# A change to a kernel

A Trainium2 kernel in raw Bass. Each change is traced through the code before it is run; then its result is given, and at the end why.

## The inputs

From the reference program:

~~~python
D_MODEL = 1024
BATCH = 1
SEQ = 256
DEPTH = 2
GRID_W = 64
CTX_LEN = 256
N_MIXERS = 2
EXPAND = 2
D_INNER = EXPAND * D_MODEL
HG_HEAD_DIM = 128
HG_HEADS = D_INNER // HG_HEAD_DIM
HG_CHUNK = 32
N_HG_LAYERS = (DEPTH + 1) // 2
MLA_NOPE_DIM = 128
MLA_ROPE_DIM = 64
MLA_V_DIM = 128
MLA_HEADS = D_INNER // MLA_V_DIM
MLA_Q_RANK = D_MODEL // 4
MLA_KV_RANK = D_MODEL // 8
MLA_SCALE = (MLA_NOPE_DIM + MLA_ROPE_DIM) ** -0.5
N_MLA_LAYERS = DEPTH // 2
ROPE_THETA = 10000.0
ROPE_AXIS_DIM = MLA_ROPE_DIM // 2
Q_BLOCK = 128
NORM_EPS = 1e-6
N_Q_HEADS = 8
N_KV_HEADS = 2
HEAD_DIM = 64
Q_PER_KV = N_Q_HEADS // N_KV_HEADS
ATTN_WIDTH = N_Q_HEADS * HEAD_DIM
KV_WIDTH = N_KV_HEADS * HEAD_DIM
WINDOW = 128
BLOCK = 128
ROPE_BASE = 10000.0
POOL_GROUPS = 4
POOL_GROUP_DIM = 64
POOL_WIDTH = POOL_GROUPS * POOL_GROUP_DIM
POOL_WINDOWS = (2, 4, 8, 16)
FOURIER_GROUPS = 4
FOURIER_GROUP_DIM = 64
FOURIER_WIDTH = FOURIER_GROUPS * FOURIER_GROUP_DIM
N_BRANCHES = 3
D_FF = 2816
def setup_inputs(seed=0):
    out = dict(first_inputs(seed))
    for name, value in second_inputs(seed + 1).items():
        if name != "x":
            out[name + "_2"] = value
    return out
def setup_inputs(seed=0):
    import zlib
    import numpy as np
    out = dict(_drawn_inputs(seed))
    spreads = {}
    factors = {'mla_qa_norm': 2.774,
     'ctx_2': 4.292,
     'norm_mix_2': 8.0,
     'norm_ffn_2': 8.0,
     'attn_sink_2': 8.0,
     'pool_scale_2': 8.0}
    for name, (base, spread) in spreads.items():
        noise = np.random.default_rng([zlib.crc32(name.encode()), seed]).standard_normal(out[name].shape)
        drawn = base * np.exp(spread * noise) if base else spread * noise
        out[name] = __import__('jax').numpy.asarray(drawn.astype(out[name].dtype))
    for name, factor in factors.items():
        out[name] = (out[name] * factor).astype(out[name].dtype)
    return out
~~~

## The kernel

This version passes the check below. Parts that the changes do not touch are left out, as marked.

~~~python
import concourse.bass as bass
from concourse import mybir
from contextlib import ExitStack, contextmanager
import numpy as np
D = 1024
KT = D // 128
CTX = 256
LAT = 256
T = CTX + LAT
NG = T // 128
EPS = 1e-6
HG_HEADS = 16
PAIRS = HG_HEADS // 2
PC = 2 * T
UNITS = PC // 128
LEVELS = 7
# ... lines 17 to 33 left out
class Steps:
    def __init__(self, eng, sem):
        self.eng, self.sem, self.n = eng, sem, 0
# ... lines 37 to 41 left out
    def link(self, ins):
        self.mark(ins)
        self.settle()
    @contextmanager
    def loop(self, first, end, per):
        base = self.n
        with self.eng.Fori(first, end) as i:
            self.n = base + (i - first) * per
            yield i
            if self.max_of(self.n) != base + (end - 1 - first) * per + per:
                raise ValueError(f"a turn links {self.max_of(self.n) - base - (end - 1 - first) * per} steps")
        self.n = base + (end - first) * per
# ... lines 54 to 56 left out
class Ring:
# ... lines 58 to 60 left out
        self.stages, self.count, self.loads = {}, 0, [0] * len(loaded)
        self.last = []
    def stage(self, name, slots, words, turns, parts, first_slot=0, at=0, total=None, turned=0, order=None):
# ... lines 64 to 69 left out
        self.stages[name] = dict(slots=slots, words=words, turns=turns, parts=parts, first=self.count, first_slot=first_slot, at=at,
# ... lines 71 to 80 left out
    def slot(self, name, j):
        s = self.stages[name]
        return self.mem[:, s["at"] + j * s["words"]:s["at"] + (j + 1) * s["words"]]
    def place(self, name, n):
        s = self.stages[name]
        return s["order"][n % s["slots"]], n // s["slots"]
    def wait_loaded(self, eng, name, j, turn):
        s = self.stages[name]
        eng.wait_ge(self.loaded[s["first_slot"] + j], s["loads"][j] + 16 * s["parts"][j] * (turn + 1))
    def fill(self, sp, name, copies, between=None):
        s = self.stages[name]
        def turn_of(t, first):
            for j in range(s["slots"]):
                need = s["need"][j] if first else s["first"] + s["slots"] * (t - 1) + j + 1
                if not first or need:
                    wait_apart(sp, self.used, need)
                for dst, src in copies(j, t):
                    sp.dma_start(dst, src).then_inc(self.loaded[s["first_slot"] + j], 16)
        if s["total"] < s["slots"] * s["turns"] or s["order"] != list(range(s["slots"])):
            for n in range(s["total"]):
                t, j = n // s["slots"], s["order"][n % s["slots"]]
                if t or s["need"][j]:
                    sp.wait_ge(self.used, s["first"] + n - s["slots"] + 1 if t else s["need"][j])
                for dst, src in copies(j, n):
                    sp.dma_start(dst, src).then_inc(self.loaded[s["first_slot"] + j], 16)
            return
        if between is not None:
            for n in range(s["total"]):
                t, j = divmod(n, s["slots"])
                between(n)
                if t or s["need"][j]:
                    sp.wait_ge(self.used, s["first"] + n - s["slots"] + 1 if t else s["need"][j])
                for dst, src in copies(j, t):
                    sp.dma_start(dst, src).then_inc(self.loaded[s["first_slot"] + j], 16)
            between(s["total"])
            return
        turn_of(0, True)
        if s["turns"] > 1:
            with sp.Fori(1, s["turns"]) as t:
                turn_of(t, False)
def build(nc, w, const, out):
    F32, I32 = mybir.dt.float32, mybir.dt.int32
    ALU, ACT, AX = mybir.AluOpType, mybir.ActivationFunctionType, mybir.AxisListType.X
    V, S, PE = nc.vector, nc.scalar, nc.tensor
    ctx = ExitStack()
    with ctx:
        def sb(name, words, dt=F32):
            return ctx.enter_context(nc.sbuf_tensor(name, [128, words], dt))[:, :]
        def sem(name):
            return ctx.enter_context(nc.semaphore(name))
        ps = ctx.enter_context(nc.psum_tensor("ps", [128, 8, 512], F32))[:, :, :]
# ... lines 132 to 134 left out
        xT = sb("xT", KT * T).rearrange("p (k t) -> p k t", k=KT)
        T_hg = xT.rearrange("p k t -> p (k t)").rearrange("p (s k t) -> p s k t", s=4, k=4)
        x_apart = nc.dram_tensor("x_apart", (128, KT * T), F32, kind="Internal").ap()
        hT = sb("hT", KT * T).rearrange("p (k t) -> p k t", k=KT)
# ... lines 139 to 156 left out
        class Place:
            def __init__(self, at=0):
                self.at = at
            def __call__(self, words):
                a, self.at = self.at, self.at + words
                if self.at > ARENA:
                    raise ValueError(f"the arena is {self.at - ARENA} words short")
# ... lines 164 to 166 left out
        v_in = [at(128) for _ in range(6)]
# ... lines 168 to 173 left out
        v_st = at(NG * 256).rearrange("p (g c) -> p g c", g=NG)
        sg = at(2 * T).rearrange("p (b t) -> p b t", b=2)
# ... lines 176 to 178 left out
        v_w = at(NG * 256).rearrange("p (g c) -> p g c", g=NG)
        kT_flat = at(2 * PC)
        kTw = kT_flat.rearrange("p (d u k) -> p d u k", d=2, u=UNITS)
        St_flat = at(2 * 2 * 3 * 128)
# ... lines 183 to 188 stand in the diff
        hg_rt, hg_rs = root, rstd
        hg_end = at.at
        at = Place()
        ozm = at(MLA_HEADS * LAT).rearrange("p (h t) -> p h t", h=MLA_HEADS)
# ... lines 193 to 265 left out
        strips_used = sem("strips_used")
# ... lines 267 to 280 left out
        proj_full, act_freed, dve_freed, sig_ready = sem("proj_full"), sem("act_freed"), sem("dve_freed"), sem("sig_ready")
# ... lines 282 to 284 left out
        kt_full, kt_free, st_full, st_ready, o_full, o_squared, ms_full, rt_ready, o_ready = (
            sem("kt_full"), sem("kt_free"), sem("st_full"), sem("st_ready"), sem("o_full"), sem("o_squared"),
# ... lines 287 to 304 left out
        sums_ready, first_sums_ready, turned_ready, p1_kept, c_ready = (
            sem("sums_ready"), sem("first_sums_ready"), sem("turned_ready"), sem("p1_kept"), sem("c_ready"))
        one_full, two_full, five_full, six_full, seven_full = (
            sem("one_full"), sem("two_full"), sem("five_full"), sem("six_full"), sem("seven_full"))
# ... lines 309 to 314 stand in the diff
        ring = Ring(ring_mem, loaded, strips_used)
        ring.stage("hg_in", 5, 2048, PAIRS, [1] * 5)
        ring.stage("hg_out", 6, 2048, 2, [1] * 6, total=8, order=[2, 3, 0, 1, 4, 5])
        ring.stage("mla_a", 2, 2048, 1, [1, 2])
# ... lines 319 to 330 left out
        norm_no = {name: n for n, (name, _) in enumerate(NORMS)}
        sq_base = {name: sum(k for _, k in NORMS[:n]) for n, (name, _) in enumerate(NORMS)}
# ... lines 333 to 335 left out
        XB = dict(hg_out=0, mla_out=16, out0=24, down0=40, out1=52, down1=68)
# ... lines 337 to 353 left out
        def norm_scalar(act, name, src, sq, n, between=lambda: None, at=0):
# ... lines 355 to 358 left out
            if name in QUARTERED:
                act.wait_ge(quarters_summed, QUARTERED.index(name) + 1)
                act.wait_ge(normed, sq_base[name])
                S.activation(root[:, at:at + n], stat(name, n), ACT.Copy).then_inc(quarters_kept, 1)
# ... lines 363 to 384 left out
        def norm_vector(dve, st, name, n, at=0):
            dve.wait_ge(root_ready, norm_no[name] + 1)
            st.link(V.reciprocal(rstd[:, at:at + n], root[:, at:at + n]))
        def modulate_coef(st, scale, gain):
            V.scalar_tensor_tensor(coef, scale, 1.0, view(gain, (1, 8), (0, 2)), ALU.add, ALU.mult).then_inc(coef_ready, 1)
# ... lines 390 to 419 left out
        def mod_keep_scalar(act, number, bank, full, count):
# ... lines 421 to 423 left out
            S.activation(mod_rows, bank[:, 0:256], ACT.Copy).then_inc(rows_kept, 1)
# ... lines 425 to 429 left out
        def mod_add_vector(dve, number, bank, dst, group, bias):
            dve.wait_ge(mod_turned, number + 1)
            V.tensor_tensor(view(dst, (4, 4), (2, 2), (1, 2), at=group * 16), view(bank, (32, 4), (128, 2), (1, 2), at=256),
                            view(vecs, (2, 4), (1, 2), (0, 2), at=group * 8 + bias), ALU.add).then_inc(mod_ready, 1)
# ... lines 434 to 481 left out
        wk = {n: w[n].rearrange("l (k p) n -> l p k n", p=128) for n in
              ("ada_w", "hg_w_in", "hg_w_out", "mla_w_in", "mla_w_qb", "mla_w_kvb", "mla_w_out", "w_mod_2", "w_in_2",
               "w_br_pool_2", "w_br_four_2", "w_out_2", "w_up_2", "w_down_2")}
        def strip(name, j, k):
            return ring.slot(name, j).rearrange("p (k n) -> p k n", k=k)
# ... lines 487 to 489 left out
        def _(sp):
# ... lines 491 to 495 left out
            hg_first = ring.stages["hg_in"]["first"]
# ... lines 497 to 503 left out
            def mod_load(i, h):
                name, l, group = mod_tiles(i, h // 2)
                k0 = h % 2 * 4
                sp.dma_start(mod0_mem if isinstance(i, int) and i == 0 else mod_mem,
                             wk[name][l][:, k0:k0 + 4, bass.ds(group * MOD_COLS, MOD_COLS)]).then_inc(mod_loaded, 16)
# ... lines 509 to 520 left out
            sp.dma_start(x_apart, xT.rearrange("p k t -> p (k t)")).then_inc(x_saved, 16)
            sp.wait_ge(vec_turned, 3)
            mod_load(0, 0)
            sp.wait_ge(strips_used, hg_first + 1)
            strip_load(1, 0)
            for h in range(1, 4):
                sp.wait_ge(strips_used, hg_first + h + 1)
# ... lines 528 to 530 left out
            def hg_turn_loads(i, last=False):
                halves_ = 4 if mod_two(i) else 2
                for h in range(4):
# ... lines 534 to 539 left out
                    if not last:
                        wait_apart(sp, strips_used, i * 5 + (hg_first + h + 1))
                        strip_load(i + 1, h)
            sp.wait_ge(strips_used, hg_first + 5)
            mod_load(1, 0)
            with sp.Fori(1, PAIRS - 2) as i:
                hg_turn_loads(i)
                wait_apart(sp, strips_used, i * 5 + (hg_first + 5))
                mod_load(i + 1, 0)
            hg_turn_loads(PAIRS - 2)
            sp.wait_ge(strips_used, (PAIRS - 2) * 5 + (hg_first + 5))
            mod_load(PAIRS - 1, 0)
            hg_turn_loads(PAIRS - 1, True)
            sp.wait_ge(strips_used, (PAIRS - 1) * 5 + (hg_first + 4))
            sp.wait_ge(x_saved, 16)
            sp.dma_start(xT.rearrange("p k t -> p (k t)"), x_apart).then_inc(x_back, 16)
            ring.fill(sp, "hg_out", lambda j, n: [(strip("hg_out", j, 16), wk["hg_w_out"][0][:, :, n * 128:n * 128 + 128])])
            mw = wk["mla_w_in"][0]
            ring.fill(sp, "mla_a", lambda j, t: [(strip("mla_a", 0, 8), mw[:, :, 0:256])] if j == 0 else
                      [(strip("mla_a", 1, 8)[:, :, 0:192], mw[:, :, 256:448]),
                       (strip("mla_a", 1, 8)[:, :, 192:256], mw[:, :, 384:448])])
            ring.fill(sp, "mla_z", lambda j, n: [(strip("mla_z", j, 8), mw[:, :, n * 256 + 448:n * 256 + 704])])
            def mla_b(j, t):
                if j == 5:
                    return [(ring.slot("mla_b", 5), const["kvbT"])]
                dst = ring.slot("mla_b", j)
                if j == 3:
                    return [(dst.rearrange("p (h c) -> p h c", h=MLA_HEADS),
                             wk["mla_w_kvb"][0][:, 0, :].rearrange("p (h c) -> p h c", h=MLA_HEADS)[:, :, 128:256])]
                qb = [wk["mla_w_qb"][0][:, k, :].rearrange("p (h c) -> p h c", h=MLA_HEADS) for k in range(2)]
# ... lines 570 to 575 left out
            ring.fill(sp, "mla_b", mla_b)
            ring.fill(sp, "mla_out", lambda j, t: [(strip("mla_out", j, 16), wk["mla_w_out"][0][:, :, bass.ds(t * 512 + j * 128, 128)])])
            def late_load(n):
                m, q = divmod(n, 4)
                if n == 0:
                    sp.wait_ge(strips_used, ring.stages["up0"]["first"] + FT)
# ... lines 582 to 584 left out
                sp.dma_start(late_w[n % 3], wk["w_mod_2"][1][:, 2 * q:2 * q + 2, LATE[m] * MOD_COLS:(LATE[m] + 1) * MOD_COLS]
# ... lines 586 to 621 left out
        def strip_used(mm):
            mm.then_inc(strips_used, 1)
# ... lines 624 to 641 left out
        def hg_first_tensor(pe):
            for q in range(4):
                if q < 3:
                    pe.wait_ge(first_loaded[q], 32)
                for idx in range(4):
                    j, m = divmod(idx, 2)
                    if q == 3 and m == 0:
                        ring.wait_loaded(pe, "hg_in", j, 0)
# ... lines 650 to 657 left out
                    if q == 3:
                        mm.then_inc(strips_used if m else proj_full, 1)
# ... lines 660 to 690 left out
        def hg_mods_tensor(pe, i, idx):
            halves_at, turns_at = mod_steps(i)
            if idx in halves_at:
# ... lines 694 to 698 left out
                elif h == 0:
                    pe.wait_ge(act_freed, 3)
# ... lines 701 to 707 left out
        def nth(i, j):
            return i * 4 + (j - 3)
        def hg_parts(j):
            wj = strip("hg_in", j, 8)
            return wj[:, 0:4, 0:128], wj[:, 4:8, 0:128], wj[:, 0:4, 128:256], wj[:, 4:8, 128:256]
        def hg_seven_tensor(pe, i, idx, between=None):
            j, second = divmod(idx, 2)
            a11, a12, a21, a22 = hg_parts(j)
            one, six = ps[:, 0, 0:256], ps[:, 0, 256:512]
            five, seven = ps[:, 1, 0:256], ps[:, 1, 256:512]
            def product(dst, left, right):
                for k in range(4):
                    mm = PE.matmul(dst, left[:, k, :], right[:, k, :], start=k == 0, stop=k == 3)
                return mm
# ... lines 722 to 734 stand in the diff
                if between is not None:
                    between()
                pe.wait_ge(one_kept, nth(i, j))
                product(one, a12, hT[:, 4:8, 0:256]).then_inc(two_full, 1)
                pe.wait_ge(seven_kept, nth(i, j))
                product(seven, a22, T_hg[:, 3])
                return
            product(five, S1_hg, T_hg[:, 0]).then_inc(five_full, 1)
            pe.wait_ge(two_kept, nth(i, j))
            pe.wait_ge(s2_ready, nth(i, j))
            product(six, a11, T_hg[:, 1]).then_inc(six_full, 1)
# ... lines 746 to 751 stand in the diff
        def hg_project_tensor(pe, i, idx):
            j, m = divmod(idx, 2)
            if m == 0:
                ring.wait_loaded(pe, "hg_in", j, i)
            n = i * 10 + idx
            first_turn = isinstance(i, int) and i == 0
            if not first_turn:
                if idx == 8:
                    pe.wait_ge(u_ready, nth(i, 3))
                else:
                    pe.wait_ge(whole_ready, nth(i, 3))
            elif idx in (6, 7):
                pe.wait_ge(act_freed, idx - 5)
            elif idx >= 8:
                pe.wait_ge(dve_freed, idx - 5)
            bank = project_bank(i, idx)
            wj = strip("hg_in", j, 8)
            if j < 4:
                for k in range(8):
                    mm = PE.matmul(bank, wj[:, k, m * 128:m * 128 + 128], hT[:, k, :], start=k == 0, stop=k == 7)
                if m == 1:
                    strip_used(mm)
                    return
                mm.then_inc(proj_full, 1)
            else:
                for g in range(2):
                    tok = (2 * m + g) * 128
                    for k in range(8):
                        mm = PE.matmul(bank[:, g * 256:g * 256 + 256], hT[:, k, tok:tok + 128], wj[:, k, :],
                                       start=k == 0, stop=k == 7)
                if m == 1:
                    strip_used(mm)
                    return
                mm.then_inc(proj_full, 1)
        def wait_projected(eng, i, idx):
            if idx % 2:
                eng.wait_ge(strips_used, ring.stages["hg_in"]["first"] + i * 5 + (idx + 1) // 2)
# ... lines 789 to 801 left out
        def hg_scores_tensor(pe, i, term):
# ... lines 803 to 806 left out
            else:
                pe.wait_ge(kc_ready, i * LEVELS + term)
# ... lines 809 to 826 left out
        def hg_turn_tensor(pe, i):
            pe.wait_ge(merged, i * LEVELS + LEVELS)
            for n in range(4):
                if n >= 2:
                    pe.wait_ge(kt_free, i * 4 + n - 1)
# ... lines 832 to 838 left out
        def hg_states_tensor(pe, i):
            pe.wait_ge(kt_free, i * 4 + 4)
# ... lines 841 to 868 left out
        def hg_core_after(pe, i, idx, diagonal=False):
# ... lines 870 to 880 left out
        def hg_close_tensor(pe, done, ready):
            def weights(n):
# ... lines 883 to 917 left out
        def mla_close_tensor(pe):
            early = MLA_HEADS - 2
            def product(t, j, k0, k1):
                for k in range(k0, k1):
                    if t == 1 and j == 1 and k == 4:
                        whole_tensor(pe, "mix0_a", CTX)
                    mm = PE.matmul(ps[:, 4 - 4 * t + j, 0:LAT], strip("mla_out", j, 16)[:, k, :], ozm[:, k, :], start=k == 0, stop=k == 15)
                return mm
# ... lines 926 to 1334 left out
        def merge_tensor(pe, l):
# ... lines 1336 to 1340 left out
            def product(s, which, left, right):
                for k in range(4):
                    mm = PE.matmul(mg_region(l, s, which, hw), left[:, k, :], right[:, k, 0:hw], start=k == 0, stop=k == 3)
                return mm
            for s in range(MS):
                t, i = divmod(s, 3)
                ring.wait_loaded(pe, name, i, t)
                a11, a12, _, a22 = mg_parts(l, s)
# ... lines 1349 to 1402 left out
        def ffn_norm_tensor(pe, l, part):
            _, lo, hi = halves(l)["_a_b".index(part) // 2]
# ... lines 1405 to 1413 left out
        def up_tensor(pe, l):
            name = f"up{l}"
            a, b, hw = up_halves(l)
            def product(f, which, left, right, ready=None):
                for k in range(4):
                    if ready:
                        ready(k)
                    mm = PE.matmul(up_region(f, which, hw), left[:, k, :], right[:, k, 0:hw], start=k == 0, stop=k == 3)
                return mm
# ... lines 1423 to 1487 left out
        def down_tensor(pe, l):
# ... lines 1489 to 1497 left out
            def first(j, k0, k1):
# ... lines 1499 to 1550 left out
        def _(pe):
# ... lines 1552 to 1570 left out
            for idx in range(4, 10):
                hg_project_tensor(pe, 0, idx)
                hg_mods_tensor(pe, 0, idx)
            pe.wait_ge(t_ready, 4)
            def hg_turn_all(i):
                for idx in range(10):
# ... lines 1577 to 1583 stand in the diff
                    hg_mods_tensor(pe, i, idx)
            with pe.Fori(1, PAIRS - 1) as i:
                hg_turn_all(i)
            hg_turn_all(PAIRS - 1)
            pe.wait_ge(act_freed, PAIRS * 6)
# ... lines 1589 to 1591 left out
            def early_out(count):
                for _ in range(count):
                    j, k = next(early)
                    if k == 0:
                        ring.wait_loaded(pe, "hg_out", *ring.place("hg_out", j))
# ... lines 1597 to 1602 left out
                    PE.matmul(ps[:, YB[j], :], strip("hg_out", ring.place("hg_out", j)[0], 16)[:, k, :], oz[:, k, :], start=k == 0, stop=False)
# ... lines 1604 to 1625 left out
        def hg_project_scalar(act, i, idx):
            wait_projected(act, i, idx)
            bank = project_bank(i, idx)
            m = idx % 2
            first_turn = isinstance(i, int) and i == 0
            if idx < 4:
                d = 1 - idx // 2
                if idx == 0 and not first_turn:
                    act.wait_ge(unpacked, i)
                    act.wait_ge(moved, i)
                S.activation(f_st[:, d, m * T:m * T + T], bank, ACT.Sigmoid)
                S.activation(k_st[:, d, m * T:m * T + T], bank, ACT.Sigmoid, scale=-1.0).then_inc(act_freed, 1)
            elif idx < 8:
                if idx >= 6:
                    act.wait_ge(dve_freed, i * 4 + idx - 5)
                S.activation(sg[:, m, :], bank, ACT.Sigmoid).then_inc(sig_ready, 1)
            else:
                S.activation(v_st[:, 2 * m:2 * m + 2, :], bank, ACT.Copy).then_inc(act_freed, 1)
# ... lines 1644 to 1646 left out
        def hg_one_scalar(act, i, j):
            act.wait_ge(one_full, nth(i, j))
            if j == 0:
                act.wait_ge(o_full, raised(i * 2 - 2))
            else:
                act.wait_ge(whole_ready, nth(i, j - 1))
            S.activation(P1_hg, ps[:, 0, 0:256], ACT.Copy).then_inc(one_kept, 1)
        def hg_seven_scalar(act, i, j):
            act.wait_ge(seven_full, nth(i, j))
            S.activation(P57_hg[:, 256:512], ps[:, 1, 256:512], ACT.Copy).then_inc(seven_kept, 1)
        def hg_two_scalar(act, i, j):
            act.wait_ge(two_full, nth(i, j))
# ... lines 1659 to 1663 left out
            S.activation(hg_part(j, 0, 256), ps[:, 0, 0:256], ACT.Copy).then_inc(two_kept, 1)
        def hg_five_scalar(act, i, j):
            act.wait_ge(five_full, nth(i, j))
            S.activation(P57_hg[:, 0:256], ps[:, 1, 0:256], ACT.Copy).then_inc(five_kept, 1)
        def hg_signed_scalar(act, i, j):
            act.wait_ge(whole_ready, nth(i, j))
            if j in (0, 3):
                S.activation(k_st[:, 1 - j // 3, :], hg_whole[j], ACT.Sigmoid, scale=-1.0).then_inc(act_freed, 1)
                act.wait_ge(act_freed, i * 6 + (2 * (j // 3) + 1))
                S.activation(hg_whole[j], hg_whole[j], ACT.Sigmoid).then_inc(act_freed, 1)
                return
            if j == 1:
                act.wait_ge(dve_freed, i * 4)
            for m in range(2):
# ... lines 1678 to 1683 stand in the diff
            else:
                act.wait_ge(merged, i * LEVELS + term - 1)
            h = 1 << (term - 1)
            S.activation(view(K_c, (2 * h, PC // (2 * h)), (h, 2), (1, h)), comb(Kw, h), ACT.Copy).then_inc(kc_ready, 1)
# ... lines 1688 to 1691 left out
        def hg_turn_scalar(act, i):
            for n in range(4):
                act.wait_ge(kt_full, i * 4 + n + 1)
                d, half = divmod(n, 2)
                S.activation(kTw[:, d, half * 4:half * 4 + 4, :], ps[:, turned_banks(i)[n % 2], :], ACT.Copy).then_inc(kt_free, 1)
# ... lines 1697 to 1705 left out
        def post_scalar(act, name, first, sq, lo):
            def src(k):
                act.wait_ge(y_kept, first[k])
                return hT[:, k, lo:lo + 256]
            norm_scalar(act, name, src, lambda k: sq[:, k, :], 256, at=lo)
        def hg_close_scalar(act):
            for j in range(4):
                wait_strip(act, "hg_out", j, 0)
                S.activation(hT[:, j, :], ps[:, YB[j], :], ACT.Copy).then_inc(y_kept, 1)
            for h in range(2):
# ... lines 1716 to 1718 left out
                for j in range(4):
                    if h == 0:
                        act.wait_ge(half_full, j + 1)
                    else:
                        wait_strip(act, "hg_out", 4 + j, 0)
                    S.activation(hT[:, 4 + j, cols], ps[:, 4 - 4 * h + j, 0:256], ACT.Copy).then_inc(y_kept, 1)
# ... lines 1725 to 1730 left out
        def mla_close_scalar(act):
            def keep(t):
                for j in range(4):
                    wait_strip(act, "mla_out", j, t)
                    S.activation(hT[:, 4 * t + j, CTX:T], ps[:, 4 - 4 * t + j, 0:LAT], ACT.Copy).then_inc(y_kept, 1)
# ... lines 1736 to 1748 left out
        def mla_scalar(act):
# ... lines 1750 to 1770 left out
            def nope_keep(p):
# ... lines 1772 to 1776 left out
                S.activation(qn[:, p % 2, :, :], ps[:, p % 2, :].rearrange("p (h t) -> p h t", h=2), ACT.Copy).then_inc(qn_kept, 1)
            def rope_keep(r):
                act.wait_ge(rope_full, r + 1)
                S.activation(qpe[:, 2 * r:2 * r + 2, :], ps[:, 4 + r % 2 * 2, :].rearrange("p (i t) -> p i t", i=2),
                             ACT.Copy).then_inc(rope_kept, 1)
            nope_keep(0)
            act.wait_ge(kvt_full, 1)
            S.activation(kvT, ps[:, 6, :].rearrange("p (g r) -> p g r", g=NG), ACT.Copy).then_inc(kvt_kept, 1)
# ... lines 1785 to 1828 left out
        def attend_scalar(act, l):
# ... lines 1830 to 1842 left out
            def heads_out(j):
                act.wait_ge(pv_full, b["pv"] + (j + 1) * (3 - l))
                S.activation(brT[:, j, CTX * l:T], ps[:, att_out(j), CTX * l:T], ACT.Copy).then_inc(pv_kept, 1)
            exps(0)
            for u, (j, g) in enumerate(units):
# ... lines 1848 to 1852 left out
                S.activation(PTb[:, 0, :], ps[:, 6, :], ACT.Copy).then_inc(pt_kept, 1)
                if u % 2 == 0:
                    act.wait_ge(pt_full, b["ptf"] + 2 * u + 2)
                    S.activation(PTb[:, 1, :], ps[:, 1, :], ACT.Copy).then_inc(k_turned, 1)
# ... lines 1857 to 1859 left out
        def branches_scalar(act, l):
            b = base(l)
            ns = 2 - l
            def four(ct):
# ... lines 1864 to 1866 left out
                S.activation(view(brT, (256, ns), (128, 2), at=(6 + ct) * T + l * 256), view(bank, (CS, ns), (128, 2)),
                             ACT.Copy).then_inc(odd_kept, 1)
# ... lines 1869 to 1874 left out
        def merge_scalar(act, l):
            n = T - CTX * l
            hw = n // 2
            for s in range(MS):
                t, i = divmod(s, 3)
                wait_strip(act, f"merge{l}", i, t)
                S.activation(P1_mg[:, 0:hw], mg_region(l, s, "P1", hw), ACT.Copy).then_inc(mg_one_kept, 1)
# ... lines 1882 to 1886 left out
        def up_scalar(act, l):
# ... lines 1888 to 1891 left out
            for f in range(FT):
                act.wait_ge(strips_used, ring.stages[f"up{l}"]["first"] + f + 1)
                S.activation(P1_up[:, 0:n // 2], up_region(f, "P1", n // 2), ACT.Copy).then_inc(p1_kept, 1)
# ... lines 1895 to 1904 left out
        def _(act):
# ... lines 1906 to 1916 left out
            def first_squares(half, n):
                cols = slice(half * 256, half * 256 + 256)
                act.wait_ge(x_copied, 4 * half + n + 1)
                S.activation(hT[:, 2 * n:2 * n + 2, cols], xT[:, 2 * n:2 * n + 2, cols], ACT.Square).then_inc(squared, 1)
            def first_quarters(half):
                act.wait_ge(quarters_summed, half + 1)
                S.activation(root[:, half * 256:half * 256 + 256], stat(("hg_pre_a", "hg_pre_b")[half], 256), ACT.Copy).then_inc(quarters_kept, 1)
# ... lines 1924 to 1939 left out
            for q in range(4):
# ... lines 1941 to 1943 left out
                S.activation(mod_rows[:, 0:128], ada_bank(q)[:, 0:128], ACT.Copy).then_inc(rows_kept, 1)
# ... lines 1945 to 1952 left out
            for idx in range(10):
                hg_mods_scalar(act, 0, idx)
                hg_project_scalar(act, 0, idx)
            def hg_turn_all(i, more=True):
# ... lines 1957 to 1963 stand in the diff
                        hg_one_scalar(act, i, j)
                        hg_seven_scalar(act, i, j)
                    if 0 < idx < LEVELS:
                        hg_keys_scalar(act, i - 1, idx + 1)
# ... lines 1968 to 1988 left out
            for term in range(2, LEVELS + 1):
# ... lines 1990 to 2023 left out
            for g, (part, lo, hi) in enumerate(halves(1)):
# ... lines 2025 to 2029 left out
                S.activation(o_out[:, g, 512:1024], ps[:, (6, 2)[g] + 1, :], ACT.Copy).then_inc(out_copied, 1)
        def hg_unpack_vector(dve, st, i):
            first = isinstance(i, int) and i == 0
            dve.wait_ge(act_freed, i * 6 + 4)
# ... lines 2034 to 2043 left out
            V.tensor_tensor(k_sum, k_st[:, 0, :], k_st[:, 1, :], ALU.add).then_inc(unpacked, 1)
        def hg_scores_vector(dve, st, i, term):
# ... lines 2046 to 2056 left out
            dve.wait_ge(kc_ready, i * LEVELS + term)
# ... lines 2058 to 2063 left out
            dve.wait_ge(merged, i * LEVELS + term)
            st.link(V.tensor_tensor(view(Tw, (PC, 2), (2 * h, n)), view(Tw, (PC, 2), (2 * h, n)),
                                    view(Tw, (PC, 2), (2 * h, n), at=h), ALU.mult))
        def hg_states_vector(dve, st, i):
            for s in range(3):
                dve.wait_ge(st_full, i * 3 + s + 1)
                for hd in range(2):
                    for d in range(2):
# ... lines 2072 to 2075 left out
                        else:
                            tot = Tw[:, d * PC + (hd * 4 + CHAIN[d][s]) * 128:][:, 0:1]
                            ins = V.scalar_tensor_tensor(dst, St[:, d, hd, s - 1, :], tot, src, ALU.mult, ALU.add)
                if s < 2:
                    st.link(ins)
                else:
                    ins.then_inc(st_ready, 1)
        def hg_turned_vector(dve):
            a, b = slice(0, 256), slice(256, 512)
            dve.wait_ge(h_ready, h_end["hg_pre"])
            dve.wait_ge(x_saved, 16)
            V.tensor_tensor(T_hg[:, 0], hT[:, 0:4, b], hT[:, 0:4, a], ALU.subtract).then_inc(t_ready, 1)
            V.tensor_tensor(T_hg[:, 2], hT[:, 4:8, b], hT[:, 0:4, b], ALU.subtract).then_inc(t_ready, 1)
            dve.wait_ge(t_ready, 2)
            V.tensor_tensor(T_hg[:, 1], hT[:, 4:8, b], T_hg[:, 0], ALU.subtract).then_inc(t_ready, 1)
            dve.wait_ge(t_ready, 3)
            V.tensor_tensor(T_hg[:, 3], hT[:, 4:8, a], T_hg[:, 1], ALU.subtract).then_inc(t_ready, 1)
# ... lines 2093 to 2100 stand in the diff
            V.tensor_tensor(hg_part(j, 0, 256), hg_part(j, 0, 256), P1_hg, ALU.add)
            dve.wait_ge(six_full, nth(i, j))
            V.tensor_tensor(P1_hg, P1_hg, ps[:, 0, 256:512], ALU.add).then_inc(u_ready, 1)
            dve.wait_ge(u_ready, nth(i, j))
            dve.wait_ge(seven_kept, nth(i, j))
            dve.wait_ge(five_kept, nth(i, j))
            st.link(V.tensor_tensor(hg_part(j, 256, 512).rearrange("p (s t) -> p s t", s=2), view(P1_hg, (0, 2), (1, 256)),
                                    P57_hg.rearrange("p (s t) -> p s t", s=2), ALU.add))
            st.mark(V.tensor_tensor(hg_part(j, 768, 256), hg_part(j, 512, 256), P57_hg[:, 0:256], ALU.add))
# ... lines 2110 to 2117 stand in the diff
        def hg_query_gate_vector(dve, i, m):
            dve.wait_ge(sig_ready, i * 4 + (m + 3))
            V.tensor_tensor(q_st[:, m * T:m * T + T], q_st[:, m * T:m * T + T], sg[:, m, :], ALU.mult).then_inc(dve_freed, 1)
        def hg_gate_vector(dve, i, idx):
# ... lines 2122 to 2125 left out
            if idx < 6:
                if idx == 4 and not first_turn:
                    dve.wait_ge(lv_full, i * 16 - 14)
                V.tensor_tensor(q_st[:, m * T:m * T + T], bank, sg[:, m, :], ALU.mult).then_inc(dve_freed, 1)
            else:
                V.tensor_tensor(view(oz, (1, T), at=(i * 2 + m) * T), bank, sg[:, m, :], ALU.mult).then_inc(dve_freed, 1)
# ... lines 2132 to 2134 left out
        def hg_read_vector(dve, st, i):
            for hd in range(2):
                zs = view(oz, (1, T), at=(i * 2 + hd) * T)
                st.link(V.tensor_tensor(zs, ps[:, OB[hd], :], zs, ALU.mult))
                V.scalar_tensor_tensor(zs, zs, vecs[:, OG:OG + 1], hg_root[hd], ALU.mult, ALU.mult).then_inc(o_ready, 1)
        def post_vector(dve, st, name, c):
            cols = slice(c * 256, c * 256 + 256)
            norm_vector(dve, st, name, 256, at=c * 256)
            for k in range(9):
                if k < 8:
                    V.tensor_tensor(hT[:, k, cols], hT[:, k, cols], rstd[:, cols], ALU.mult).then_inc(normed, 1)
                if k:
                    dve.wait_ge(normed, sq_base[name] + k)
                    V.scalar_tensor_tensor(xT[:, k - 1, cols], hT[:, k - 1, cols], coef_post[:, k - 1, c:c + 1], xT[:, k - 1, cols],
                                           ALU.mult, ALU.add).then_inc(x_added, 1)
# ... lines 2150 to 2159 left out
        def mla_vector(dve, st):
# ... lines 2161 to 2189 left out
            def rope_turn(r):
# ... lines 2191 to 2194 left out
                two = lambda ap: view(ap, (0, 2), (1, LAT))
# ... lines 2196 to 2224 left out
            for n in range(4):
                dve.wait_ge(x_turned, KT + n + 1)
                V.tensor_copy(xT[:, 2 * n:2 * n + 2, 0:CTX], ps[:, n, :].rearrange("p (k t) -> p k t", k=2)).then_inc(x_copied, 1)
# ... lines 2228 to 2309 left out
        def mg_first_vector(dve, l, s):
            a11, _, a21, a22 = mg_parts(l, s)
# ... lines 2312 to 2393 left out
        def up_vector(dve, st, l):
# ... lines 2395 to 2413 left out
            def conv(f):
                dve.wait_ge(tap_ready, 2 * (FT * l + f + 1))
                dve.wait_ge(c_ready, FT * l + f + 1)
                for k, (d0, s0) in ((0, (1, 0)), (2, (0, 1))):
                    for part in range(2):
                        dst = view(acc, (256, ns), (1, 255), at=(f % 2 * 2 + part) * T + d0)
                        src = C_up[f % 2][:, part, 0:n].rearrange("p (s t) -> p s t", s=ns)[:, :, s0:s0 + 255]
                        ins = V.scalar_tensor_tensor(dst, src, tap(l, k, f, part), dst, ALU.mult, ALU.add)
# ... lines 2422 to 2430 left out
            def first_sums(f):
                a11, _, a21, a22 = up_parts(l, f)
# ... lines 2433 to 2495 left out
        def _(dve):
# ... lines 2497 to 2505 left out
            def columns_in(half, n):
                dve.wait_ge(x_turned, 4 * half + n + 1)
                V.tensor_copy(xT[:, 2 * n:2 * n + 2, half * 256:half * 256 + 256], ps[:, n, :].rearrange("p (k t) -> p k t", k=2)).then_inc(x_copied, 1)
# ... lines 2509 to 2515 left out
            def first_coef(q):
                dve.wait_ge(mod_turned, q + 1)
                V.tensor_tensor(view(mod_a[0], (16, 2), (2, 2), (1, 2), at=q * 4), view(ada_bank(q), (64, 2), (32, 2), (1, 2), at=256),
                                view(vecs, (8, 2), (1, 2), (0, 2), at=ADAB + 2 * q), ALU.add).then_inc(mod_ready, 1)
                dve.wait_ge(mod_ready, q + 1)
                V.scalar_tensor_tensor(coef[:, 2 * q:2 * q + 2, :], mod_a[0][:, 8 + 2 * q:10 + 2 * q, :], 1.0,
                                       view(vecs, (1, 2), (0, 2), at=PRE + 2 * q), ALU.add, ALU.mult).then_inc(coef_ready, 1)
# ... lines 2523 to 2555 left out
            hg_sums_vector(dve, st, 1, 0)
            hg_mods_vector(dve, 0, 1)
            def core(i, gates, first=False, more=True):
# ... lines 2559 to 2570 left out
                if gates and not more:
                    hg_mods_vector(dve, i + 1, 1)
                if not first:
                    for hd in range(2):
                        hg_root_vector(dve, i - 1, hd)
# ... lines 2576 to 2586 stand in the diff
            for hd in range(2):
                hg_root_vector(dve, PAIRS - 1, hd)
            hg_read_vector(dve, st, PAIRS - 1)
            dve.wait_ge(h_ready, h_end["hg_pre"])
            post_coef(st, mod_a[0][:, 16:24, :], vecs[:, POST:POST + 8])
            dve.wait_ge(mod_ready, LATE_FIRST)
            modulate_coef(st, mod_a[1][:, 8:16, :], vecs[:, PRE + 8:PRE + 16])
            dve.wait_ge(x_back, 16)
            for c, part in enumerate(("_a", "_b")):
# ... lines 2596 to 2600 left out
                normed_vector("mla_pre" + part, lambda k: xT[:, k, cols], lo, lo + 256, at=lo)
# ... lines 2602 to 2607 left out
            normed_vector("mix0_a", lambda k: xT[:, k, 0:CTX], 0, CTX)
# ... lines 2609 to 2611 left out
            normed_vector("mix0_b", lambda k: xT[:, k, CTX:T], CTX, T, at=CTX)
            for l in range(2):
# ... lines 2614 to 2631 left out
                for c, (part, lo, hi) in enumerate(halves(l)):
# ... lines 2633 to 2641 left out
                    else:
                        norm_vector(dve, st, "final" + part, 128, at=lo)
                        normed_vector("final" + part, lambda k: xT[:, k, CTX + lo:CTX + hi], lo, hi, at=lo)
                        dve.wait_ge(o_turned, 2 * c + 1)
                        V.tensor_copy(o_out[:, c, 0:512], ps[:, (6, 2)[c], :]).then_inc(out_kept, 1)
        def move_pool(pool, i):
            if not (isinstance(i, int) and i == 0):
                pool.wait_ge(st_ready, i)
            wait_apart(pool, act_freed, i * 6 + 4)
# ... lines 2651 to 2653 left out
            wait_apart(pool, act_freed, i * 6 + 6)
            nc.gpsimd.tensor_copy(v_w, v_st).then_inc(moved, 1)
        @block.gpsimd
        def _(pool):
            pool.dma_start(masks_i, const["masks"]).then_inc(msk_loaded, 16)
            move_pool(pool, 0)
            with pool.Fori(1, PAIRS) as i:
                for j in range(4):
                    a11, a12, _, _ = hg_parts(j)
                    pool.wait_ge(s3_ready, nth(i, j))
                    pool.wait_ge(one_kept, nth(i, j))
                    nc.gpsimd.tensor_tensor(a11, S1_hg, a11, ALU.subtract).then_inc(s2_ready, 1)
# ... lines 2666 to 2671 stand in the diff
            nc.gpsimd.memset(poolw, 0.0).then_inc(pool_step, 1)
            for dst, name in ((cosb, "cosb"), (sinb, "sinb"), (rotb, "rotb"), (cosm, "cosm"), (sinm, "sinm"), (rotm, "rotm"),
                              (amask, "amask"), (poolm, "poolm"), (dftm, "dftm"), (dftc, "dftc")):
                pool.dma_start(dst, const[name]).then_inc(tab_loaded, 16)
# ... lines 2676 to 2683 left out
            for l in range(2):
# ... lines 2685 to 2687 left out
                G.tensor_tensor(T_mg[:, 0, :, 0:hw], h_rest, h_top, ALU.subtract).then_inc(mg_turned, 1)
                G.tensor_tensor(T_mg[:, 3, :, 0:hw], h_top, hT[:, 0:4, a], ALU.subtract).then_inc(mg_turned, 1)
                pool.wait_ge(mg_turned, 4 * l + 2)
                G.tensor_tensor(T_mg[:, 1, :, 0:hw], h_rest, T_mg[:, 3, :, 0:hw], ALU.subtract).then_inc(mg_turned, 1)
                pool.wait_ge(mg_turned, 4 * l + 3)
                G.tensor_tensor(T_mg[:, 2, :, 0:hw], hT[:, 4:8, a], T_mg[:, 1, :, 0:hw], ALU.subtract).then_inc(mg_turned, 1)
                for s in range(MS):
                    a11, a12, _, _ = mg_parts(l, s)
                    sums = S_mg[s % 2]
                    pool.wait_ge(mg_first_sums, MS * l + s + 1)
                    steps.link(G.tensor_tensor(sums[:, 1], sums[:, 0], a11, ALU.subtract))
                    G.tensor_tensor(sums[:, 3], a12, sums[:, 1], ALU.subtract).then_inc(mg_sums, 1)
                pool.wait_ge(y_ready, raised(8 * l + 8))
                for f in range(FT):
# ... lines 2702 to 2704 left out
                    a11, a12, a21, a22 = up_parts(l, f)
# ... lines 2706 to 2712 left out
                    G.tensor_tensor(sums[:, 3], a12, sums[:, 1], ALU.subtract).then_inc(sums_ready, 1)
# ... lines 2714 to 2768 left out
def kernel(**inputs):
# ... lines 2770 to 2773 left out
    def give(name, a):
        a = np.ascontiguousarray(a)
        arrays[name] = a
        return nc.dram_tensor(name, a.shape, mybir.dt.from_np(a.dtype), kind="ExternalInput").ap()
# ... lines 2778 to 2785 left out
~~~

## The check

Each version is built for the chip and then run in the instruction-level simulator with its race detector on. The run must end, and the outputs must be finite and agree with the reference within bounds. A version can fail by a data race, a semaphore race, a deadlock, NaN or inf, wrong values, a read of memory that it has not written, or a refusal by the build. The simulator fills memory that was never written with NaN and refuses most reads of bytes that still belong to an earlier tile. The race detector takes semaphore waits and drains, with what follows from them, as order. Queue order serves between TensorE's matmuls and transposes, except in the row-tile case below; on another engine it does not order a compute instruction's write after an earlier compute instruction's read, whatever the distance. It also counts as data races, when nothing orders them, two engines on one PSUM bank and 32-partition quadrant, reads included; two matmuls from different row tiles of one tiling mode into one bank and quadrant; and two Pool instructions in which different Q7 cores both read or both write the same 16 partitions, the cores being counted from each operand's start partition. A wait on an engine's compute instruction covers its earlier compute instructions. Most reads of SBUF or PSUM bytes last written under another tensor's name are refused, padding included.

## Change 1, to the kernel above

~~~diff
--- before.py
+++ after.py
@@ -183,6 +183,8 @@
         St = St_flat.rearrange("p (d h s v) -> p d h s v", d=2, h=2, s=3)
         S1_hg = kT_flat[:, 0:512].rearrange("p (k n) -> p k n", k=4)
         z_hg = kT_flat[:, 512:512 + PC]
+        S1_v = sg.rearrange("p b t -> p (b t)")[:, 0:512].rearrange("p (k n) -> p k n", k=4)
+        v_quarter = lambda c, h: v_st[:, 2 * h:2 * h + 2, 128 * c:128 * c + 128]
         P1_hg, P57_hg = St_flat[:, 0:256], St_flat[:, 256:768]
         o_sq = k_sum.rearrange("p (h t) -> p h t", h=2)
         masks = at(LEVELS * 128)
@@ -309,6 +311,8 @@
         one_kept, two_kept, five_kept, seven_kept = sem("one_kept"), sem("two_kept"), sem("five_kept"), sem("seven_kept")
         s3_ready, s2_ready, s4_ready, t_ready, u_ready, whole_ready = (
             sem("s3_ready"), sem("s2_ready"), sem("s4_ready"), sem("t_ready"), sem("u_ready"), sem("whole_ready"))
+        v_full, v_copied, v_added, v_first_sums, v_s2, v_s4 = (
+            sem("v_full"), sem("v_copied"), sem("v_added"), sem("v_first_sums"), sem("v_s2"), sem("v_s4"))
         x_saved, x_back = sem("x_saved"), sem("x_back")
         tap_ready, conv_ready, sf_ready, hid_ready = sem("tap_ready"), sem("conv_ready"), sem("sf_ready"), sem("hid_ready")
         o_turned, out_kept, out_copied, out_stored = sem("o_turned"), sem("out_kept"), sem("out_copied"), sem("out_stored")
@@ -722,13 +726,11 @@
             if not second:
                 ring.wait_loaded(pe, "hg_in", j, i)
                 if j == 0:
-                    pe.wait_ge(act_freed, i * 6 - 1)
+                    pe.wait_ge(act_freed, i * 6)
                 else:
                     pe.wait_ge(u_ready, nth(i, j - 1))
                 product(one, a11, hT[:, 0:4, 0:256]).then_inc(one_full, 1)
-                if j == 0:
-                    pe.wait_ge(act_freed, i * 6)
-                else:
+                if j:
                     pe.wait_ge(whole_ready, nth(i, j - 1))
                 pe.wait_ge(s3_ready, nth(i, j))
                 product(seven, a21, T_hg[:, 2]).then_inc(seven_full, 1)
@@ -746,6 +748,36 @@
             pe.wait_ge(five_kept, nth(i, j))
             pe.wait_ge(s4_ready, nth(i, j))
             strip_used(product(five, a12, hT[:, 4:8, 256:512]))
+        def value_region(n):
+            return ps[:, (0, 5, 1)[n], 0:256]
+        def hg_value_tensor(pe, i, idx):
+            a11, a12, a21, a22 = hg_parts(4)
+            one, two, five = (value_region(n) for n in range(3))
+            def product(dst, tokens, weights, fresh):
+                for g in range(2):
+                    for k in range(4):
+                        mm = PE.matmul(dst[:, g * 128:g * 128 + 128], tokens[:, k, g * 128:g * 128 + 128], weights[:, k, :],
+                                       start=fresh and g == 0 and k == 0, stop=k == 3, skip_group_check=g == 1 or not fresh)
+                return mm
+            if idx == 8:
+                ring.wait_loaded(pe, "hg_in", 4, i)
+                pe.wait_ge(u_ready, nth(i, 3))
+                product(one, hT[:, 0:4, 0:256], a11, True).then_inc(v_full, 1)
+                pe.wait_ge(whole_ready, nth(i, 3))
+                pe.wait_ge(v_first_sums, i)
+                product(five, T_hg[:, 0], S1_v, True).then_inc(v_full, 1)
+                pe.wait_ge(kt_free, i * 4)
+                product(two, hT[:, 4:8, 0:256], a12, True).then_inc(v_full, 1)
+                pe.wait_ge(v_copied, i * 3 - 2)
+                pe.wait_ge(v_s2, i)
+                product(one, T_hg[:, 1], a11, False).then_inc(v_full, 1)
+                return
+            pe.wait_ge(v_copied, i * 3)
+            product(one, T_hg[:, 2], a21, False).then_inc(v_full, 1)
+            pe.wait_ge(v_s4, i)
+            product(five, hT[:, 4:8, 256:512], a12, False).then_inc(v_full, 1)
+            pe.wait_ge(act_freed, i * 6 + 5)
+            strip_used(product(one, T_hg[:, 3], a22, False))
         FIRST_BANKS = (0, 1, 2, 3, 4, 5, 0, 1, 0, 1)
         def project_bank(i, idx):
             return ps[:, FIRST_BANKS[idx] if isinstance(i, int) and i == 0 else idx % 2, :]
@@ -1577,7 +1609,7 @@
                     if idx < 8:
                         hg_seven_tensor(pe, i, idx, (lambda: hg_scores_tensor(pe, i - 1, 0)) if idx == 0 else None)
                     else:
-                        hg_project_tensor(pe, i, idx)
+                        hg_value_tensor(pe, i, idx)
                     if idx == 7:
                         pe.wait_ge(mod_ready, mod_number(i, 1 if mod_two(i) else 0) + 1)
                     hg_core_after(pe, i - 1, idx)
@@ -1678,6 +1710,21 @@
                 if j == 2:
                     act.wait_ge(dve_freed, i * 4 + (m + 1))
                 S.activation(sg[:, m, :], hg_part(j, m * T, T), ACT.Sigmoid).then_inc(sig_ready, 1)
+        def hg_value_scalar(act, i, idx):
+            region = lambda n: value_region(n).rearrange("p (g c) -> p g c", g=2)
+            if idx == 8:
+                act.wait_ge(v_full, i * 6 - 5)
+                S.activation(v_quarter(0, 0), region(0), ACT.Copy).then_inc(v_copied, 1)
+                act.wait_ge(v_full, i * 6 - 4)
+                S.activation(v_quarter(1, 0), region(2), ACT.Copy).then_inc(v_copied, 1)
+                act.wait_ge(v_full, i * 6 - 2)
+                S.activation(v_quarter(0, 1), region(0), ACT.Copy).then_inc(v_copied, 1)
+                return
+            act.wait_ge(v_full, i * 6 - 1)
+            S.activation(v_quarter(1, 1), region(0), ACT.Copy).then_inc(act_freed, 1)
+            act.wait_ge(v_added, i * 3)
+            act.wait_ge(strips_used, ring.stages["hg_in"]["first"] + i * 5 + 5)
+            S.activation(v_quarter(1, 0), region(0), ACT.Copy).then_inc(act_freed, 1)
         def hg_keys_scalar(act, i, term):
             if term == 1:
                 act.wait_ge(unpacked, i + 1)
@@ -1957,7 +2004,7 @@
                 for idx in range(10):
                     j = idx // 2
                     if idx >= 8:
-                        hg_project_scalar(act, i, idx)
+                        hg_value_scalar(act, i, idx)
                     elif idx % 2:
                         hg_five_scalar(act, i, j)
                     elif idx:
@@ -2093,8 +2140,18 @@
         def hg_sums_vector(dve, st, i, j):
             a11, _, a21, a22 = hg_parts(j)
             ring.wait_loaded(dve, "hg_in", j, i)
-            st.link(V.tensor_tensor(S1_hg, a21, a22, ALU.add))
-            V.tensor_tensor(a21, a11, a21, ALU.subtract).then_inc(s3_ready, 1)
+            st.link(V.tensor_tensor(S1_v if j == 4 else S1_hg, a21, a22, ALU.add))
+            V.tensor_tensor(a21, a11, a21, ALU.subtract).then_inc(v_first_sums if j == 4 else s3_ready, 1)
+        def hg_value_vector(dve, i):
+            region = lambda n: value_region(n).rearrange("p (g c) -> p g c", g=2)
+            dve.wait_ge(v_copied, i * 3 - 2)
+            dve.wait_ge(v_full, i * 6 - 3)
+            V.tensor_tensor(v_quarter(0, 0), v_quarter(0, 0), region(1), ALU.add).then_inc(v_added, 1)
+            dve.wait_ge(v_copied, i * 3)
+            dve.wait_ge(v_full, i * 6)
+            V.tensor_tensor(v_quarter(0, 1), v_quarter(0, 1), region(2), ALU.add).then_inc(v_added, 1)
+            dve.wait_ge(act_freed, i * 6 + 5)
+            V.tensor_tensor(v_quarter(1, 1), v_quarter(1, 1), v_quarter(1, 0), ALU.add).then_inc(v_added, 1)
         def hg_gather_vector(dve, st, i, j):
             dve.wait_ge(one_kept, nth(i, j))
             dve.wait_ge(two_kept, nth(i, j))
@@ -2110,8 +2167,7 @@
             dve.wait_ge(strips_used, ring.stages["hg_in"]["first"] + i * 5 + (j + 1))
             st.settle()
             V.tensor_tensor(hg_part(j, 256, 512), hg_part(j, 256, 512), ps[:, 1, :], ALU.add).then_inc(whole_ready, 1)
-            if j < 3:
-                hg_sums_vector(dve, st, i, j + 1)
+            hg_sums_vector(dve, st, i, j + 1)
         def hg_read_gate_vector(dve, i, m):
             dve.wait_ge(sig_ready, i * 4 + (m + 1))
             V.tensor_tensor(view(oz, (1, T), at=(i * 2 + m) * T), z_hg[:, m * T:m * T + T], sg[:, m, :], ALU.mult).then_inc(dve_freed, 1)
@@ -2576,11 +2632,12 @@
                     hg_read_vector(dve, st, i - 1)
                 hg_states_vector(dve, st, i)
                 if gates:
+                    hg_value_vector(dve, i + 1)
                     if more:
                         hg_sums_vector(dve, st, i + 2, 0)
                     hg_unpack_vector(dve, st, i + 1)
             core(0, True, True)
-            with st.loop(2, PAIRS - 1, LEVELS + 16) as i:
+            with st.loop(2, PAIRS - 1, LEVELS + 17) as i:
                 core(i - 1, True)
             core(PAIRS - 2, True, more=False)
             core(PAIRS - 1, False)
@@ -2666,6 +2723,13 @@
                     pool.wait_ge(two_kept, nth(i, j))
                     pool.wait_ge(s2_ready, nth(i, j))
                     nc.gpsimd.tensor_tensor(a12, a12, a11, ALU.subtract).then_inc(s4_ready, 1)
+                a11, a12, _, _ = hg_parts(4)
+                pool.wait_ge(v_first_sums, i)
+                pool.wait_ge(v_copied, i * 3 - 2)
+                nc.gpsimd.tensor_tensor(a11, S1_v, a11, ALU.subtract).then_inc(v_s2, 1)
+                pool.wait_ge(v_full, i * 6 - 3)
+                pool.wait_ge(v_s2, i)
+                nc.gpsimd.tensor_tensor(a12, a12, a11, ALU.subtract).then_inc(v_s4, 1)
                 move_pool(pool, i)
             pool.wait_ge(o_ready, raised(2 * PAIRS))
             pool.dma_start(ctx2_in, w["ctx_2"][0].rearrange("(g p) d -> p g d", p=128)).then_inc(ctx2_loaded, 16)
~~~

### Trace

1. Hunks in order.
 - Names: `S1_v` views words 0:512 of `sg`; `v_quarter(c, h)` views `v_st`.
 - Six semaphores: `v_full`, `v_copied`, `v_added`, `v_first_sums`, `v_s2`, `v_s4`.
 - `hg_seven_tensor`: the j == 0 waits on `act_freed` merge into one, at `i * 6`.
 - New `hg_value_tensor`: strip 4, `hT`, all four `T_hg` parts; banks 0, 5 and 1, columns 0:256.
 - PE turn: idx 8 and 9 call it instead of `hg_project_tensor`.
 - New `hg_value_scalar`: copies PSUM to `v_st`; ACT turn calls it.
 - `hg_sums_vector` takes j = 4; new `hg_value_vector`; `hg_gather_vector` now calls sums for j = 3 too.
 - `core` calls `hg_value_vector`; the loop's step count goes from `LEVELS + 16` to `LEVELS + 17`.
 - Pool: two subtractions on strip 4 before `move_pool(pool, i)`.

2. Is the algebra right? With h blocks b11, b21, b12, b22, `hg_turned_vector` makes T0 = b12-b11, T1 = b22-T0, T2 = b22-b12, T3 = b21-T1. The sums make S1 = a21+a22, a21 := a11-a21; Pool makes a11 := S1-a11, a12 := a12-(new a11). Bank 0 successively holds P1, P1+P6, P1+P6+P7, then that plus a22·T3. Bank 1 holds P5, then P5+P3; bank 5 holds P2. The quarters become P1+P2, P1+P6+P5+P3, P1+P6+P7+P5, and P1+P6+P7+a22·T3. These are the four Winograd results, and channel and token blocks match `v_quarter`. Values agree if the operands are intact.

3. Are the written-bits right? `start=fresh and g == 0 and k == 0` clears the bank once; g = 1 finds clear bits and overwrites, and later products with start false add. The Trainium skill's PSUM page gives exactly this: a first matmul clears the whole bank's bits on its quadrants, and a later one overwrites where the bit is clear. Closed for the three regions as printed.

4. Counts. Turn 1: `v_full` reaches 1 (P1), 2 (P5), 3 (P2), 4 (P6), 5 (P7), 6 (P3). Waits `i * 6 - 5`, `-4`, `-3`, `-2`, `-1`, `i * 6` give 1 to 6. Turn 4 gives 19 to 24, turn 7 gives 37 to 42. `v_copied` makes three per turn, with waits at 1 and 3 in turn 1. `act_freed` still makes six per turn: two from `hg_signed_scalar` j = 0, two from j = 3, two at idx 9. One new link per turn explains 17. Counts close.

5. PSUM banks. Bank 0: ACT reads P1, and PE adds P6 after `pe.wait_ge(v_copied, i * 3 - 2)`; P7 follows `v_copied` at `i * 3`; the last product follows `act_freed` at `i * 6 + 5`. Bank 1: DVE reads it after `v_full` at `i * 6`; the next turn's writer waits `act_freed`, whose last increment follows `act.wait_ge(v_added, i * 3)`. Bank 5 is also read before that. Who else uses bank 5 inside turn i depends on left-out lines, `turned_banks` among them; `kt_free` at `i * 4` is printed.

6. `v_st` reuse: could ACT overwrite it while Pool still copies turn i-1? ACT's first copy needs `v_full`, PE needs `u_ready` at `nth(i, 3)`, which needs `six_full`, which needs `s2_ready` at `nth(i, 3)`, a Pool instruction after `move_pool` of i-1. A wait on Pool's instruction covers earlier ones. The final `move_pool` wait of `act_freed` at `i * 6 + 6` follows `v_added`. Closed.

7. Strip 4 writes. DVE waits for the load, then `st.link` orders S1 before a21 is overwritten. Pool's a11 write follows `v_copied` (PE done with a11) and `v_first_sums`; its a12 write follows `v_full` at `i * 6 - 3`, the end of P2. The strip's release is on the last product, after `v_s4`. Closed.

8. `S1_v` lies on `sg`. It is written after `gather` for j = 3; `st.settle()` there covers DVE's earlier reads of `sg`. Whether the query gates precede that gather sits in `core`'s left-out lines, so nothing is concluded. Later ACT writes to `sg` follow `v_full` at `i * 6 - 2`, which covers both PE's and Pool's reads.

9. Could ACT's wait on `v_added` cycle? DVE reaches `hg_value_vector` after `hg_states_vector`, which needs PE's states; PE's printed idx 9 waits need only `v_copied`, `v_s4` and the fifth `act_freed`. No cycle in printed lines.

10. `T_hg` is a new read in the value products; who else touches those bytes? `T_hg = xT.rearrange(...)`: it is the whole of `xT`. The original columns were saved to `x_apart`, and SP brings them back:
 `sp.wait_ge(strips_used, (PAIRS - 1) * 5 + (hg_first + 4))`
 `sp.wait_ge(x_saved, 16)`
 `sp.dma_start(xT.rearrange("p k t -> p (k t)"), x_apart).then_inc(x_back, 16)`
 With PAIRS = 8 the threshold is hg_first + 39. In turn 7, strip j raises `strips_used` to hg_first + 35 + j + 1, as `hg_gather_vector` also waits. So 39 is the last product of strip 3, and 40 is the last value product.

11. Was 39 enough before? Strip 4 then went through `hg_project_tensor`, which reads `hT` and the strip only; the last `T_hg` read was in strip 3. Now turn 7 reads `T_hg[:, 0]`, `T_hg[:, 1]`, `T_hg[:, 2]` and `T_hg[:, 3]` after count 39: even the first of them waits `whole_ready` at `nth(i, 3)`, which DVE raises only after waiting for that same count.

12. Does something else hold the DMA back? `x_saved` was complete long before. `hg_turn_loads(PAIRS - 1, True)` precedes it, with some lines left out; a wait there for strip 4's use would make the printed 39 superfluous, and with `last` the next strips' waits are skipped. The reload is meant to start under strip 4. None of the printed waits names `v_full` or hg_first + 40. The diff has no hunk in SP's program. So the DMA write into all of `xT` and PE's reads of `T_hg` are unordered, and the DMA may start as soon as strip 3 ends.

13. Weighing. Algebra, counts and the printed bank order close; bank 5 and `sg` rest partly on left-out lines. The reload of `xT` against the last turn's value products is a write against reads with no ordering path, met on every run by the race detector. Overwritten T operands could also spoil pair 7's values, but the output comparison comes after the race. Forecast: a data race on `xT`/`T_hg` in turn PAIRS - 1.

Verdict before the run: it fails with a data race (chance of passing: 5 in 100).

### Result

The version failed with a data race.

~~~text
RaceCondition: Single-core race (core 0)
READ(xT) without proper synchronization with prior op WRITE(xT) that updates x_back to 16, but this READ only waited on x_back >= 0. The prior op is SDMA packets on HWDGE queue of SP (qSPDynamicHW) engines 0,1,2,3,4,5,6,7,8,9,10,11,12,13,14,15 (#82 on engine 0).
Prior Instruction I-206 :  SP DMACopy wait:S[x_saved]>=16 out=[dt.float32@xT_set:[[4096, 128], [1, 4096]]] in=[dt.float32@x_apart_set:[[4096, 128], [1, 4096]]] queue=qSPDynamicHW mode=Copy oob_is_err=True cce_op=AluOpType.bypass single_packet=False ant_dge_precooked=True  update:S[x_back]+=16
Current Instruction I-2092 :  PE Matmult wait:S[v_first_sums]>=7 out=[dt.float32@ps_set+512:[[4096, 128], [1, 128]]] in=[dt.float32@arena_set+14336:[[29100, 128], [1, 128]], dt.float32@xT_set:[[4096, 128], [1, 128]]] start_tensor_calc=True stop_tensor_calc=False tile_size=(128, 128) tile_position=(0, 0) 
~~~

## Trying a fix

Steps 10 to 12 found this fault. I-206 is the SP copy of `x_apart` over `xT`, released at hg_first + 39. I-2092 is turn 7's P5 product, waiting `v_first_sums` >= 7 and reading `T_hg[:, 0]`. The reload must wait for strip 4's last product, count hg_first + 40.

~~~diff
--- before.py
+++ after.py
@@ -555,5 +555,5 @@
             mod_load(PAIRS - 1, 0)
             hg_turn_loads(PAIRS - 1, True)
-            sp.wait_ge(strips_used, (PAIRS - 1) * 5 + (hg_first + 4))
+            sp.wait_ge(strips_used, (PAIRS - 1) * 5 + (hg_first + 5))
             sp.wait_ge(x_saved, 16)
             sp.dma_start(xT.rearrange("p k t -> p (k t)"), x_apart).then_inc(x_back, 16)
~~~

Count hg_first + 40 is raised by `product(one, T_hg[:, 3], a22, False)` of turn 7, which follows every other `T_hg` read in PE's order, so the reload comes after all of them. Turn 7's own loads are issued before the wait, and the printed `hg_out` uses come after it, so no cycle shows. Left-out users of bank 5 or `sg` after the last turn, and the rounding of the value products, remain as smaller risks. Chance of passing: 85 in 100.

The patched version passed the check.

The pass confirms that hg_first + 40 closes the race and that the later wait causes no deadlock; the patched version was not run on a chip. The patch cures the fault and keeps every value product. It gives up the overlap of the reload with strip 4. The `hg_out` fills, next in SP's program, now also stand behind the later count, though their destinations are ring slots. Those whose slots are free could be issued before the reload; that would not mend the race, since the reload needs the later wait either way.

## Why change 1 failed

An overwrite has to be ordered after the last read of the bytes, by its own wait or by another path. Old strip 4 code read no `T_hg`, so the former count was late enough. TensorE matmuls complete in order, so the last value product's increment covers all earlier reads.

A chip would be exposed too: the Trainium skill's page "Trainium Architecture — The Big Picture" calls unsynced concurrent access to the same memory a real hazard, and the reload could replace T operands before they are read. Not run on a chip.

The trace in hindsight. The forecast of the failure was right. Steps 10 to 12 decided it, and they hold. Steps 5, 8, 9 and 12 rested partly on left-out lines: the other users of bank 5, the place of the query gates before the last gather, and the omitted SP and PE lines. The patched version changes none of the value products' code, so its pass settles for the simulator the doubts over bank 5, `sg` and a cycle. The message settles that no unseen SP wait guarded the reload.

To carry over. When a change adds reads of a buffer that is later overwritten, check that the overwrite is still ordered after the new last reader, even if the overwriting engine's or queue's code is not in the diff.
